# Two-layer hybrid of masked attention, gated state-space scan and windowed pooling

A Trainium2 kernel in Tile, and a series of changes to it. Each change is traced through the code, then its result is given.

Weights stream from DRAM into five `wr` tiles; ScalarE copies each half into a rounded `wh` tile (six slots), VectorE writes the remainder into `wl` (five slots), and TensorE uses three products per output and `k` slice of a weight half. Most blocks of matmuls fill a two-bank `psg` tile, and a generator such as `post_q`, `post_xs` or `post_z` evacuates and processes it in steps that `tick()` advances between matmul groups. Generators order themselves through keys in `done`, while accesses to the same tile are ordered by tracked dependencies. At the end of each layer, eight output blocks are accumulated over eight mix tiles, their squares are summed through a matmul with `ones`, and the residual is added.

## The inputs

The reference program's inputs, by name, type and shape:

~~~text
x: float32 [1, 256, 2048]
meta_tokens: float32 [16, 2048]
pre_norm_w: float32 [2, 2048]
post_norm_w: float32 [2, 2048]
w_in: float32 [2, 2048, 10864]
pool_w: float32 [2, 4, 256, 256]
pool_scale: float32 [2, 1024]
conv_w: float32 [2, 4, 3072]
conv_b: float32 [2, 3072]
dt_bias: float32 [2, 32]
a_log: float32 [2, 32]
d_skip: float32 [2, 32]
ssd_norm_w: float32 [2, 2048]
w_out: float32 [2, 4096, 2048]
~~~

## The kernel

This version passes the check below. Parts that the changes do not touch are left out, as marked.

~~~python
import math
from contextlib import ExitStack
import numpy as np
import concourse.bass as bass
import concourse.tile as tile
from concourse import mybir
from concourse._compat import with_exitstack
F32 = mybir.dt.float32
F32R = mybir.dt.float32r
AF = mybir.ActivationFunctionType
OP = mybir.AluOpType
AX = mybir.AxisListType
PSUM = bass.MemoryType.PSUM
DRAM = bass.MemoryType.DRAM
P = 128
T = 272
NM = 16
DM = 2048
EPS = 1e-6
NEG = -1.0e30
SEG = ((16, 144, 0, 144), (144, 272, 144, 416))
NCONV = 24
PRE, POST, CW, CB, NW, PSC, DSK = 0, 16, 32, 128, 152, 168, 176
MSK = 192
NPAR = 193
# ... lines 26 to 32 left out
        def add(kind, i, s0, s1=None):
            s1 = s0 + P if s1 is None else s1
            b.append((kind, i, (s0, s1)))
# ... lines 36 to 57 left out
PLAN = Plan()
QSIDE = ("q", "ag", "z", "pg")
RAWB, HIB = 5, 6
UPDG = (1, 3, 5, 7)
SQV = ((), (3, 6))
PVW = (2, 2, 2, 3)
IQW = 2
PLQ = 1
MY = 27
PNY, PGY = 2, 3
VY = 2
XY = 2
LEAD = (
    {(): "f0 s f1", (0, 1): "f2", (0, 2): "f3 f4", (1, 0): "f5", (1, 3): "f6", (2, 1): "f7"},
    {(): "u1 u3 u5 u7 u0 f0 f1", (0, 3): "u2", (1, 0): "f2 f3 u4", (2, 0): "f4", (3, 0): "f5 u6", (4, 0): "f6",
     (5, 0): "f7"},
)
RY = 4
HY = 2
BY = 1
I32 = mybir.dt.int32
RSQ = float(0x5F1FF800)
K1, K2 = 0.703952253, 2.38924456
KF = 0.375 * K1
Q = (-4.0961533, 6.848241, -6.055245, 3.6124318)
KQ = 0.76395603
@with_exitstack
def hybrid(ctx: ExitStack, tc: tile.TileContext, I, out, dbg=None, layers=2):
    nc = tc.nc
    dbg = dbg or {}
    const = ctx.enter_context(tc.tile_pool(name="const", bufs=1))
    slots = ctx.enter_context(tc.tile_pool(name="slots", bufs=1))
    wraw = ctx.enter_context(tc.tile_pool(name="wraw", bufs=RAWB))
    wsp = ctx.enter_context(tc.tile_pool(name="wsp", bufs=HIB))
    pr = ctx.enter_context(tc.tile_pool(name="pr", bufs=9))
    wk = ctx.enter_context(tc.tile_pool(name="wk", bufs=1))
    sm = ctx.enter_context(tc.tile_pool(name="sm", bufs=2))
    psg = ctx.enter_context(tc.tile_pool(name="psg", bufs=2, space=PSUM))
    psa = ctx.enter_context(tc.tile_pool(name="psa", bufs=4, space=PSUM))
    dram = ctx.enter_context(tc.tile_pool(name="dram", bufs=1, space=DRAM))
    ctx.enter_context(tc.manual_schedule())
    V, A, G, TE = nc.vector, nc.scalar, nc.gpsimd, nc.tensor
    def pair(name):
        return pr.tile([P, 2, T], F32, name=name, tag="pair")
    def aux(name):
        return psa.tile([P, 512], F32, name=name, tag="a")
    def rep8(ap):
        return bc(ap[:, None, :], [ap.shape[0], 8, 16])
    def by8(ap):
        return ap.rearrange("p (e s) -> p e s", e=8)
    def dump(name, ap):
        if name in dbg:
            nc.gpsimd.dma_start(dbg[name], ap)
    def bc(ap, shape):
        return ap.to_broadcast(shape)
    gens = []
    def spawn(g, delay=0):
        gens.append([delay, g])
    def tick():
        for e in list(gens):
            if e[0] > 0:
                e[0] -= 1
                continue
            try:
                e[0] = (next(e[1]) or 1) - 1
            except StopIteration:
                gens.remove(e)
    blocks = PLAN.blocks
    nblk = len(blocks)
    NLEAD = 2
# ... lines 128 to 148 left out
    def load(upto):
        while lpos[0] < min(upto, len(seq)):
            kind, l, b, q = seq[lpos[0]]
            n = P if kind == "m" else 256
            src = {"m": I["wm"], "i": I["wi"], "o": I["wo"], "p": I["plw"]}[kind]
            src = src[l, q] if kind == "m" else src[l, b] if kind == "p" else src[l, b, q]
            r = wraw.tile([P, src.shape[1], n], F32, name=f"wr{lpos[0]}", tag="wr")
            nc.sync.dma_start(r, src)
            raws[lpos[0]] = r
            lpos[0] += 1
    def split(j, jl=None):
        jl = j - 1 if jl is None else jl
        while hpos[0] < min(j, len(hseq)):
            i = hpos[0]
            w, h = hseq[i]
            load(w + RAWB)
            r = raws[w]
            hi = wsp.tile([P, 2, r.shape[2]], F32R, name=f"wh{i}", tag="wh", bufs=HIB)
            A.copy(hi, r[:, 2 * h:2 * h + 2])
            his[i] = hi
            hpos[0] += 1
        while opos[0] < min(jl, len(hseq)):
            i = opos[0]
            w, h = hseq[i]
            r = raws[w]
            lo = wsp.tile([P, 2, r.shape[2]], F32R, name=f"wl{i}", tag="wl", bufs=HIB - 1)
            V.tensor_tensor(lo, r[:, 2 * h:2 * h + 2], his[i].bitcast(F32), op=OP.subtract)
            los[i] = lo
            if h or seq[w][0] == "p":
                raws.pop(w)
            opos[0] += 1
    def gemm_h(outs, u, half, c0, first, last):
        split(cur[0] + HIB)
        hi, lo = his.pop(cur[0]), los.pop(cur[0])
        cur[0] += 1
        for c, o in enumerate(outs):
            t1 = c0[c] if isinstance(c0, tuple) else c0
            o = o[:, t1:T]
            for k2 in range(2):
                k = 2 * half + k2
                w_h, w_l = hi[:, k2, c * P:(c + 1) * P], lo[:, k2, c * P:(c + 1) * P]
                TE.matmul(o, w_h, u[:, 0, k, t1:T], start=first and k == 0, stop=False)
                TE.matmul(o, w_h, u[:, 1, k, t1:T], start=False, stop=False)
                TE.matmul(o, w_l, u[:, 0, k, t1:T], start=False, stop=last and k == 3)
    def gemm_q(outs, u, c0, first, last):
        for half in range(2):
            gemm_h(outs, u, half, c0, first, last)
    def gemm_e(outs, u, c0, between):
        w = []
        split(cur[0] + HIB)
        for _ in range(2):
            w.append((his.pop(cur[0]), los.pop(cur[0])))
            cur[0] += 1
        for c, o in enumerate(outs):
            for k in range(4):
                w_h, w_l = (x[:, k % 2, c * P:(c + 1) * P] for x in w[k // 2])
                TE.matmul(o[:, c0:T], w_h, u[:, 0, k, c0:T], start=False, stop=False)
                TE.matmul(o[:, c0:T], w_h, u[:, 1, k, c0:T], start=False, stop=False)
                TE.matmul(o[:, c0:T], w_l, u[:, 0, k, c0:T], start=False, stop=k == 3)
            between(c)
    def gemm_t(outs, m, first, last):
        for half in range(2):
            split(cur[0] + HIB)
            hi, lo = his.pop(cur[0]), los.pop(cur[0])
            cur[0] += 1
            for b, o in enumerate(outs):
                for k2 in range(2):
                    k = 2 * half + k2
                    m_h, m_l = (m[:, i, k, NM + b * P:NM + (b + 1) * P] for i in range(2))
                    TE.matmul(o, m_h, hi[:, k2], start=first and k == 0, stop=False)
                    TE.matmul(o, m_l, hi[:, k2], start=False, stop=False)
                    TE.matmul(o, m_h, lo[:, k2], start=False, stop=last and k == 3)
    def rsqrt_g(y, v, t):
        G.tensor_scalar(y.bitcast(I32), v.bitcast(I32), -0.5, RSQ, op0=OP.mult, op1=OP.add)
        G.tensor_tensor(t, y, y, op=OP.mult)
        G.tensor_tensor(t, t, v, op=OP.mult)
        G.tensor_scalar(t, t, -1.0, K2, op0=OP.mult, op1=OP.add)
        G.tensor_tensor(y, y, t, op=OP.mult)
        G.tensor_tensor(t, y, y, op=OP.mult)
        G.tensor_tensor(v, t, v, op=OP.mult)
        G.tensor_scalar(t, v, K1 ** 4, -10.0 / 3 * K1 * K1, op0=OP.mult, op1=OP.add)
        G.tensor_tensor(t, t, v, op=OP.mult)
        G.tensor_scalar(t, t, KF, 5.0 * KF, op0=OP.mult, op1=OP.add)
        G.tensor_tensor(y, y, t, op=OP.mult)
    def rsqrt_v(y, v, w, p):
        V.tensor_scalar(y.bitcast(I32), v.bitcast(I32), -0.5, RSQ, op0=OP.mult, op1=OP.add)
        V.tensor_tensor(w, y, y, op=OP.mult)
        V.tensor_tensor(w, w, v, op=OP.mult)
        V.scalar_tensor_tensor(p, w, Q[0], w, op0=OP.add, op1=OP.mult)
        V.scalar_tensor_tensor(p, p, Q[1], w, op0=OP.add, op1=OP.mult)
        V.scalar_tensor_tensor(p, p, Q[2], w, op0=OP.add, op1=OP.mult)
        V.scalar_tensor_tensor(y, p, Q[3], y, op0=OP.add, op1=OP.mult)
    warm = const.tile([P, 1], F32, name="warm")
    V.memset(warm, 0.0)
    A.activation(warm, warm, AF.Copy)
    par = const.tile([P, 2, NPAR], F32, name="par")
    hs = [slots.tile([P, 8, T], F32, name=f"x{i}", tag=f"S{4 + i}") for i in range(2)]
    def load_x(eng, i, k):
        eng.dma_start(hs[i // 2][:, 4 * (i % 2) + k:4 * (i % 2) + k + 2], I["xT"][i, :, k:k + 2])
    def load_half(i, h):
        if not h:
            raws[i] = wraw.tile([P, 4, 256 if i else P], F32, name=f"wr{i}", tag="wr")
        src = I["wi"][0, i - 1, 0] if i else I["wm"][0, 0]
        nc.sync.dma_start(raws[i][:, 2 * h:2 * h + 2], src[:, 2 * h:2 * h + 2])
        lpos[0] = max(lpos[0], i + 1)
# ... lines 254 to 267 left out
    for i in range(2):
        t = const.tile([P, 2, 16 + T], F32, name=f"xpad{i}")
        G.memset(t[:, :, 0:16], 0.0)
        xpad.append(t)
    ikh = const.tile([P, 2, T], F32R, name="ikh")
    ikl = const.tile([P, 2, T], F32R, name="ikl")
    G.memset(ikh.bitcast(F32), 0.0)
    G.memset(ikl.bitcast(F32), 0.0)
    cst = const.tile([P, 3, P], F32, name="cst")
    ident, tri, tri8 = (cst[:, i] for i in range(3))
    ones_r = const.tile([P, P], F32R, name="ones")
    ones = ones_r.bitcast(F32)
    G.memset(ones, 1.0)
    dtc = const.tile([P, 2, 2, 32], F32, name="dtc")
    pfix = const.tile([P, 4, 16], F32, name="pfix")
    xpi, xpdone = [0], set()
    def next_xpad():
        n = xpi[0]
        xpi[0] += 1
        while n > 1 and n - 2 not in xpdone:
            yield 1
        return xpad[n % 2], n
    h1d = dram.tile([4, P, 4, T], F32, name="h1d", tag="h1d")
    SHQ = [i ^ 16 for i in range(32)]
    SHI = [(i ^ 8) if i < 16 else i for i in range(32)]
    NB = (16, P, P)
    TB = ((0, 16), (16, 144), (144, 272))
    def layer(L, hs):
        t0 = 0 if L == 0 else NM
        last = L == layers - 1
        TQ = T - t0
        pa = par[:, L]
        if L == 0:
            SU, SA, SS, SP_ = (0, 1, 2, 3), (4, 5), (6, 7, 8, 9), (10, 11)
        else:
            SU, SA, SS, SP_ = (4, 5, 6, 7), (8, 9), (0, 1, 2, 3), (10, 11)
        SO, SR = (SU[0], SU[1]), (SU[2], SU[3])
        done = set()
        def until(key):
            while key not in done:
                yield 1
        us = [slots.tile([P, 2, 4, T], F32R, name=f"u{L}_{i}", tag=f"S{SU[i]}") for i in range(4)]
        acc = wk.tile([P, 2, T], F32, name="acc", tag="H")
        def hsl(i):
            return hs[i // 2][:, 4 * (i % 2):4 * (i % 2) + 4]
        def make_u(i, k0, k1):
            h, u = hsl(i), us[i]
            for k in range(k0, k1):
                pw = pa[:, PRE + 4 * i + k:PRE + 4 * i + k + 1]
                A.activation(u[:, 0, k], h[:, k], AF.Copy, scale=pw)
                V.scalar_tensor_tensor(u[:, 1, k], h[:, k], pw, u[:, 0, k].bitcast(F32),
                                       op0=OP.mult, op1=OP.subtract)
        def feed(p):
            make_u(p // 2, 2 * (p % 2), 2 * (p % 2) + 2)
        def square_u(p):
            s = acc if p == 0 else pair(f"sq{L}_{p}")
            A.activation(s, hs[p // 4][:, 2 * (p % 4):2 * (p % 4) + 2], AF.Square)
            if p:
                (V if p in SQV[L] else G).tensor_tensor(acc, acc, s, op=OP.add)
# ... lines 327 to 349 left out
        r = wk.tile([P, T], F32, name=f"r{L}", tag="r")
        rope = wk.tile([P, 4, T], F32, name=f"rope{L}", tag="rope")
        scm = wk.tile([P, 1088], F32, name="scm", tag="yg")
        sc, mb = scm[:, 0:416], scm[:, 432:864]
        ks = wk.tile([P, 4, T], F32R, name="ks", tag="xdt")
        vS = wk.tile([P, 5, 256], F32R, name="vS", tag="xdd")
        vh, vl, v0 = vS[:, 0:2], vS[:, 2:4], vS[:, 4]
        def early():
            nc.sync.dma_start(rope, I["rope"])
            if L == 0:
                nc.sync.dma_start(dtc, I["dtc"])
                nc.sync.dma_start(pfix, I["pfix"])
            nc.sync.dma_start(mb, I["mask"])
        def rope_v(dst, ps, nch, c0, idx):
            b = 2 if idx else 0
            n = T - c0
            t = pair("ropet")
            for i, p_ in enumerate(ps if isinstance(ps, list) else [ps[:, :nch]]):
                p_ = p_[:, None, :] if isinstance(ps, list) else p_
                m = p_.shape[1]
                V.stream_shuffle(t[:, i:i + m, c0:T], p_[:, :, c0:T], SHI if idx else SHQ)
                V.tensor_tensor(dst[:, i:i + m, c0:T], p_[:, :, c0:T], bc(rope[:, b:b + 1, c0:T], [P, m, n]), op=OP.mult)
            G.tensor_tensor(t[:, :nch, c0:T], t[:, :nch, c0:T], bc(rope[:, b + 1:b + 2, c0:T], [P, nch, n]), op=OP.mult)
            G.tensor_tensor(dst[:, :nch, c0:T], dst[:, :nch, c0:T], t[:, :nch, c0:T], op=OP.add)
        def dump_m(name, ap):
            if name in dbg:
                nc.gpsimd.dma_start(dbg[name][:, :, t0:], ap[:, :, t0:])
        def evac_r(dst, ps, nch, c0):
            V.tensor_tensor(dst, ps[:, :nch, c0:T], bc(r[:, None, c0:T], [P, nch, T - c0]), op=OP.mult)
        iw = wk.tile([P, 2, 16], F32, name="iw", tag="iw")
        dt = wk.tile([P, 3, 32], F32, name="dt", tag="dt")
        cs = wk.tile([P, 3, 32], F32, name="cs", tag="cs")
        wd = wk.tile([P, 2, 32], F32, name="wd", tag="wd")
        dec = wk.tile([P, 32], F32, name="dec", tag="dec")
        csd = dram.tile([32, T], F32, name=f"csd{L}", tag=f"csd{L}")
        def post_misc(ps):
# ... lines 386 to 401 left out
            dx = sm.tile([P, 3, 48], F32, name="dx", tag="dx", bufs=1)
# ... lines 403 to 413 left out
            def st(name):
                return sm.tile([P, 3, 32], F32, name=name, tag=name, bufs=1)
            h_ = [wk.tile([P, n], F32, name="dtw", tag=tag) for n, tag in ((256, "bt"), (T, "cbm"))]
            n_, w_, z_, z2 = (t[:, o:o + 96].rearrange("p (b h) -> p b h", b=3) for t in h_ for o in (0, 96))
            x_, p_ = st("sx"), st("sp")
            ae = sm.tile([P, 1, 32], F32, name="ae", tag="ae", bufs=1)
# ... lines 420 to 457 left out
            cst_ = pr.tile([32, T], F32, name="csT", tag="pair")
# ... lines 459 to 465 left out
        mixA = [slots.tile([P, 2, 4, T], F32R, name=f"mixA{L}_{i}", tag=f"S{s}") for i, s in enumerate(SA)]
        mixS, mixP = [None] * 4, []
        def mix_out(mix, f, c0, n):
            m, c = mix
            A.copy(m[:, 0, c:c + n, c0:T], f)
            V.tensor_tensor(m[:, 1, c:c + n, c0:T], f, m[:, 0, c:c + n, c0:T].bitcast(F32), op=OP.subtract)
        def post_iq(i, ps):
# ... lines 473 to 477 left out
            qh = pr.tile([P, 2, T], F32R, name="iqh", tag="pair")
            A.copy(qh[:, :, NM:], qr[:, :, NM:])
            yield 1
            ql = pr.tile([P, 2, T], F32R, name="iql", tag="pair")
# ... lines 482 to 520 left out
            if i == 3:
                dump(f"sc{L}", sc)
                V.tensor_tensor(sc, sc, mb[:, 0:416], op=OP.add)
                for it in range(8):
                    for _, _, m0, m1 in SEG:
                        m8 = sm.tile([P, 8], F32, name="m8", tag="m8", bufs=4)
# ... lines 527 to 529 left out
                V.tensor_scalar(sc, sc, -2.0e38, NEG, op0=OP.is_gt, op1=OP.mult)
                V.tensor_tensor(mb[:, 0:416], mb[:, 0:416], sc, op=OP.add)
                dump(f"mb{L}", mb)
                done.add("mb")
        def post_k(i, ps):
            kT = kv_["k"] = wk.tile([P, 2, T], F32, name="kT", tag="H")
            rope_v(kT, ps, 2, 0, False)
            done.add(("ev", "k", i))
            yield 2
            A.copy(ks[:, 0:2], kT)
            yield 1
            V.tensor_tensor(ks[:, 2:4], kT, ks[:, 0:2].bitcast(F32), op=OP.subtract)
            done.add("k")
        def post_v(i, ps):
            vt = pair("vt")
            evac_r(vt, ps, 2, 0)
            done.add(("ev", "v", i))
            vr = pair("vr")
            for c in range(2):
                A.copy(by8(vr[:, c, 0:128]), rep8(vt[:, c, 0:16]))
            yield VY
            pv = aux("pv")
            pv2 = aux("pv2")
            for c in range(2):
                TE.transpose(pv2[:, c * P:c * P + P], vr[:, c, 0:128], ident)
                for b in range(2):
                    TE.transpose(pv[:, b * 256 + c * P:b * 256 + c * P + P], vt[:, c, 16 + P * b:16 + P * b + P], ident)
            pvb = pv.rearrange("p (b d) -> p b d", b=2)
            msk = pa[:, MSK:MSK + 1]
# ... lines 559 to 561 left out
            V.scalar_tensor_tensor(v0[64:96], pv2[64:96, 0:256], msk[64:96], v0[64:96].bitcast(F32),
                                   op0=OP.mult, op1=OP.subtract)
            V.tensor_tensor(vl, pvb, vh.bitcast(F32), op=OP.subtract)
            done.add("v")
        att = {}
        kv_ = {}
        pTs = {}
        def head(i, c, qr, qs, ot):
            kv = (2 * i + c) // 4
            kT = kv_["k"]
            lg = pr.tile([P, 432], F32, name="lg", tag="pair")
            pl = aux("pl")
            TE.matmul(pl[:, 0:144], qr[:, c, 16:144], kT[:, kv, 0:144], start=True, stop=True)
            TE.matmul(pl[:, 144:416], qs[:, 0, c], ks[:, kv], start=True, stop=False)
            TE.matmul(pl[:, 144:416], qs[:, 0, c], ks[:, 2 + kv], start=False, stop=False)
            TE.matmul(pl[:, 144:416], qs[:, 1, c], ks[:, kv], start=False, stop=True)
            segs = [(0, 144, P), (144, 416, P)]
            if t0 == 0:
                TE.matmul(pl[0:16, 416:432], qr[:, c, 0:16], kT[:, kv, 0:16], start=True, stop=True)
                segs.append((416, 432, 16))
            SC = 128.0 ** -0.5
            V.scalar_tensor_tensor(lg[:, 0:416], pl[:, 0:416], SC, mb[:, 0:416], op0=OP.mult, op1=OP.add)
            if t0 == 0:
                V.scalar_tensor_tensor(lg[0:16, 416:432], pl[0:16, 416:432], SC, mb[0:16, 416:432],
                                       op0=OP.mult, op1=OP.add)
            nm = [sm.tile([P, 1], F32, name="nm", tag=f"nm{j}") for j in range(len(segs))]
            su = [sm.tile([P, 1], F32, name="su", tag=f"su{j}") for j in range(len(segs))]
# ... lines 589 to 596 left out
            lr = pr.tile([P, 3, 128], F32, name="lr", tag="pair")
# ... lines 598 to 611 left out
            if c == 0:
                pTs[i] = slots.tile([P, 2176], F32R, name="pT", tag=f"S{SP_[i % 2]}")
# ... lines 614 to 650 left out
        def post_q(i, ps):
            qr = pair("qr")
            rope_v(qr, ps, 2, t0, False)
            done.add(("ev", "q", i))
            ot = pair("ot")
            att[i] = ot
            yield 2
            for s in ("k", "v"):
                yield from until(s)
            qs = pr.tile([P, 2, 2, 128], F32R, name="qs", tag="pair")
            A.copy(qs[:, 0], qr[:, :, 144:272])
            yield 1
            V.tensor_tensor(qs[:, 1], qr[:, :, 144:272], qs[:, 0].bitcast(F32), op=OP.subtract)
            yield 1
            yield from until(f"p{i - 1}_1" if i else "mb")
            h0, h1 = head(i, 0, qr, qs, ot), head(i, 1, qr, qs, ot)
            spawn(h0)
            spawn(h1, 2)
        def gate(ps, c0, key):
            g_ = pair("gate")
            evac_r(g_[:, :, c0:T], ps, 2, c0)
            done.add(("ev",) + key)
            yield 1
            A.activation(g_[:, :, c0:T], g_[:, :, c0:T], AF.Silu)
            yield 1
            return g_
        def post_ag(i, ps):
            g_ = yield from gate(ps, t0, ("ag", i))
            yield 1
            yield from until(f"o{i}")
            ot = att.pop(i)
            G.tensor_tensor(g_[:, :, t0:T], g_[:, :, t0:T], ot[:, :, t0:T], op=OP.mult)
            yield 1
            dump_m(f"mixA{L}_{i}", g_)
            mix_out((mixA[i // 2], 2 * (i % 2)), g_[:, :, t0:T], t0, 2)
            done.add(f"mixA{i}")
        sd = {}
        def conv(x, dst, ch, n):
            for c in range(2):
                w = pa[:, CW + 4 * ch[c]:CW + 4 * ch[c] + 4]
                A.activation(dst[:, c], x[:, c, 13:13 + T], AF.Identity, scale=w[:, 0:1],
                             bias=pa[:, CB + ch[c]:CB + ch[c] + 1])
            yield 1
            for j in range(1, 4):
                for c in range(2):
                    w = pa[:, CW + 4 * ch[c]:CW + 4 * ch[c] + 4]
                    V.scalar_tensor_tensor(dst[:, c], x[:, c, 13 + j:13 + j + T], w[:, j:j + 1], dst[:, c],
                                           op0=OP.mult, op1=OP.add)
            xpdone.add(n)
            yield 1
            A.activation(dst, dst, AF.Silu)
        def post_xs(i, ps):
            g, j = i // 2, i % 2
            xp, n = yield from next_xpad()
            evac_r(xp[:, :, 16:], ps, 2, 0)
            done.add(("ev", "xs", i))
            yield 1
            if j == 0:
                if g:
                    yield from until(f"y{g - 1}")
                sd[g] = {"x": {}}
            else:
                while g not in sd or 0 not in sd[g]["x"]:
                    yield 1
            s = sd[g]
            x = s["x"][j] = pair("xs")
            yield from conv(xp, x, (4 * g + 2 * j, 4 * g + 2 * j + 1), n)
            xr = pair("xr")
            for c in range(2):
                A.copy(by8(xr[:, c, 0:128]), rep8(x[:, c, 0:16]))
            yield 1
            if j == 0:
                yield from until("cs")
                if g == 0:
                    for a_ in range(4):
                        yield from until(f"mixA{a_}")
                s["xdt"] = wk.tile([P, 3, 8, 64], F32, name="xdt", tag="xdt")
                s["xdd"] = wk.tile([P, 3, 512], F32R, name="xdd", tag="xdd")
                s["csb"] = slots.tile([P, 8, T], F32, name="csb", tag=f"S{SP_[0]}")
                nc.sync.dma_start(s["csb"], csd[8 * g:8 * g + 8].rearrange("h t -> (h t)").partition_broadcast(P)
                                    .rearrange("p (h t) -> p h t", h=8))
                s["yg"] = wk.tile([P, 4, T], F32, name="yg", tag="yg")
            else:
                while "yg" not in s:
                    yield 1
            px = aux("px")
            px0 = aux("px0")
            for c in range(2):
                TE.transpose(px0[:, c * P:c * P + P], xr[:, c, 0:128], ident)
                for b in range(2):
                    TE.transpose(px[:, b * 256 + c * P:b * 256 + c * P + P], x[:, c, 16 + b * P:16 + b * P + P], ident)
# ... lines 742 to 752 left out
            for b, d in ((0, x0), (1, x1)):
                G.tensor_tensor(d.rearrange("p (h d) -> p h d", h=4), xdt[:, b, hsl_],
                                bc(wd[:, b, hg:hg + 4].unsqueeze(2), [P, 4, 64]), op=OP.mult)
            yield XY
            h0_, h1_, l1_ = (xdd[:, b, 256 * j:256 * j + 256] for b in range(3))
            A.copy(h0_, x0)
            A.copy(h1_, x1)
            yield 1
            V.tensor_tensor(h0_[32:64], x0[32:64], h0_[32:64].bitcast(F32), op=OP.subtract)
            V.tensor_tensor(l1_, x1, h1_.bitcast(F32), op=OP.subtract)
            done.add(f"xdd{g}_{j}")
        def post_BC(g, ps):
            s = sd[g]
            x = pair("BC")
            bt = wk.tile([P, 3, P], F32R, name="bt", tag="bt")
            xp, n = yield from next_xpad()
            if t0:
                V.tensor_tensor(xp[:, 0, 16:], ps[:, 0, :T], r, op=OP.mult)
                V.tensor_tensor(xp[:, 1, 12 + t0:], ps[:, 1, t0 - 4:T], r[:, t0 - 4:], op=OP.mult)
            else:
                evac_r(xp[:, :, 16:], ps, 2, 0)
            done.add(("ev", "BC", g))
            yield 1
            yield from conv(xp, x, (16 + g, 20 + g), n)
            br = pair("br")[:, 0, 0:128]
            bT, cT = x[:, 0], x[:, 1]
            A.copy(by8(br), rep8(bT[:, 0:16]))
            yield BY
            pb = aux("pb")
            TE.transpose(pb[:, 0:P], br, ident)
            TE.transpose(pb[:, P:2 * P], bT[:, 16:144], ident)
# ... lines 784 to 790 left out
            cbm = wk.tile([P, T], F32, name="cbm", tag="cbm")
# ... lines 792 to 800 left out
            H = wk.tile([P, 2, 8, 64], F32, name="H", tag="H")
# ... lines 802 to 807 left out
            TE.matmul(p1, bt[:, 1], xdd[:, 2], start=False, stop=False)
            TE.matmul(p1, bt[:, 2], xdd[:, 1], start=False, stop=True)
            A.copy(H[:, 0].rearrange("p h d -> p (h d)"), p0)
            G.tensor_tensor(H[:, 1], H[:, 0], bc(dec[:, 8 * g:8 * g + 8].unsqueeze(2), [P, 8, 64]), op=OP.mult)
            csb = s["csb"]
            M = slots.tile([P, 8, T], F32, name="M", tag=f"S{SP_[1]}")
            s["M"], s["C"] = M, cT
            for c in range(4):
                spawn(decay(g, c, M, csb, cbm), c)
            yield 1
            V.tensor_tensor(H[:, 1].rearrange("p h d -> p (h d)"), H[:, 1].rearrange("p h d -> p (h d)"), p1, op=OP.add)
        def decay(g, c, M, csb, cbm):
            hh = slice(2 * c, 2 * c + 2)
            for h in range(2 * c, 2 * c + 2):
                hg = 8 * g + h
                for b in range(2):
                    sl = slice(16 + b * P, 144 + b * P)
                    V.tensor_scalar(M[:, h, sl], csb[:, h, sl], cs[:, 1 + b, hg:hg + 1], 0.0,
                                    op0=OP.subtract, op1=OP.min)
                if t0 == 0:
                    V.tensor_scalar(M[0:16, h, 0:16], csb[0:16, h, 0:16], cs[0:16, 0, hg:hg + 1], 0.0,
                                    op0=OP.subtract, op1=OP.min)
            yield 1
            A.activation(M[:, hh, 16:], M[:, hh, 16:], AF.Exp)
            if t0 == 0:
                A.activation(M[0:16, hh, 0:16], M[0:16, hh, 0:16], AF.Exp)
            for j in range(2):
                A.activation(csb[64 * j:64 * j + 64, 2 * c, 16:], csb[64 * j:64 * j + 64, 2 * c + j, 16:], AF.Exp)
            yield 1
            G.tensor_tensor(M[:, hh, 16:], M[:, hh, 16:], bc(cbm[:, None, 16:], [P, 2, 256]), op=OP.mult)
            if t0 == 0:
                G.tensor_tensor(M[0:16, hh, 0:16], M[0:16, hh, 0:16], bc(cbm[0:16, None, 0:16], [16, 2, 16]),
                                op=OP.mult)
            done.add(f"M{g}_{c}")
        def ssd_y(g, c, yo):
            s = sd[g]
            M, H, csb, xdt, cT = s["M"], s["H"], s["csb"], s["xdt"], s["C"]
            py = aux("py")
            if t0 == 0:
                for j in range(2):
                    h = 2 * c + j
                    TE.matmul(py[64 * j:64 * j + 64, 0:16], xdt[0:16, 0, h], M[0:16, h, 0:16], start=True, stop=True)
            for b in range(2):
                sl = slice(16 + b * P, 144 + b * P)
                for j in range(2):
                    h = 2 * c + j
                    TE.matmul(py[64 * j:64 * j + 64, sl], xdt[:, 1 + b, h], M[:, h, sl], start=True, stop=True)
            ph = aux("ph")
            for b in range(2):
                sl = slice(16 + b * P, 144 + b * P)
                TE.matmul(ph[:, sl], H[:, b, 2 * c:2 * c + 2].rearrange("p h d -> p (h d)"), cT[:, sl],
                          start=True, stop=True)
            V.tensor_tensor(yo[:, c % 2, 16:], ph[:, 16:T], csb[:, 2 * c, 16:], op=OP.mult)
            V.scalar_tensor_tensor(s["yg"][:, c, t0:], s["x"][c // 2][:, c % 2, t0:],
                                   pa[:, DSK + 4 * g + c:DSK + 4 * g + c + 1], py[:, t0:T], op0=OP.mult, op1=OP.add)
        def post_z(i, ps):
            g, j = i // 2, i % 2
            zg = yield from gate(ps, t0, ("z", i))
            s = sd[g]
            yg = s["yg"]
            yo = None
            for c in (2 * j, 2 * j + 1):
                yield from until(f"M{g}_{c}")
                yield 1
                yo = yo or pair("yo")
                ssd_y(g, c, yo)
            yield 1
            V.tensor_tensor(yg[:, 2 * j:2 * j + 2, 16:], yg[:, 2 * j:2 * j + 2, 16:], yo[:, :, 16:], op=OP.add)
            ysl = yg[:, 2 * j:2 * j + 2, t0:]
            V.tensor_tensor(ysl, ysl, zg[:, :, t0:T], op=OP.mult)
            q = pair("ysq")
            A.activation(q[:, :, t0:], ysl, AF.Square)
            G.tensor_tensor(q[:, 0, t0:], q[:, 0, t0:], q[:, 1, t0:], op=OP.add)
            if j == 0:
                s["q"] = q
                done.add(f"q{g}")
                return
            done.add(f"y{g}")
            yield from until(f"q{g}")
            qs = pr.tile([P, 2, T], F32R, name="ysr", tag="pair")
            G.tensor_tensor(qs[:, 0, t0:], q[:, 0, t0:], s["q"][:, 0, t0:], op=OP.add)
            G.tensor_tensor(q[:, 0, t0:], q[:, 0, t0:], s["q"][:, 0, t0:], op=OP.add)
            G.tensor_tensor(qs[:, 1, t0:], q[:, 0, t0:], qs[:, 0, t0:].bitcast(F32), op=OP.subtract)
            yield PNY
            pn = aux("pn")
            for k in range(2):
                TE.matmul(pn[:, t0:T], ones_r, qs[:, k, t0:], start=k == 0, stop=k == 1)
            yield 1
            v = s["q"][:, 0, t0:]
            V.tensor_scalar(v, pn[:, t0:T], 1.0 / 512, EPS, op0=OP.mult, op1=OP.add)
            rg = q[:, 0, t0:]
            rsqrt_g(rg, v, q[:, 1, t0:])
            yield PGY
            for c in range(4):
                V.scalar_tensor_tensor(yg[:, c, t0:], yg[:, c, t0:], pa[:, NW + 4 * g + c:NW + 4 * g + c + 1], rg,
                                       op0=OP.mult, op1=OP.mult)
            dump_m(f"mixS{L}_{g}", yg)
            m = slots.tile([P, 2, 4, T], F32R, name=f"mixS{L}_{g}", tag=f"S{SS[g]}")
            mixS[g] = m
            yield 1
            mix_out((m, 0), yg[:, :, t0:], t0, 4)
            done.add(f"mixS{g}")
        pl_, ys = {}, {}
        def post_pv(i, ps):
            x, n = yield from next_xpad()
            c0 = max(t0 - (2 << i), 0)
            evac_r(x[:, :, 16 + c0:], ps, 2, c0)
            done.add(("ev", "pv", i))
            if i == 0:
                yield from until("y3")
            w = 2 << i
            d, src = 1, x
            while d < w:
                lo = 16 - (w - 2 * d)
                nx = wk.tile([P, 2, 16 + T], F32, name="pw", tag="xdt" if d in (1, 4) else "xdd")
                G.tensor_tensor(nx[:, :, lo:], src[:, :, lo:], src[:, :, lo - d:16 + T - d], op=OP.add)
                src, d = nx, 2 * d
            G.tensor_tensor(src[:, :, 16:32], src[:, :, 16:32], bc(pfix[:, i:i + 1], [P, 2, 16]), op=OP.mult)
            yield PVW[i]
            y = pair("py_")
            V.scalar_tensor_tensor(y, src[:, :, 16:], 1.0 / w, x[:, :, 16:], op0=OP.mult, op1=OP.subtract)
            xpdone.add(n)
            yield 1
            yh = pr.tile([P, 2, T], F32R, name="pyh", tag="pair")
            A.copy(yh, y)
            yield 1
            yl = pr.tile([P, 2, T], F32R, name="pyl", tag="pair")
            V.tensor_tensor(yl, y, yh.bitcast(F32), op=OP.subtract)
            ys[i] = (yh, yl)
            yield 1
            done.add(f"ys{i}")
        def pool_mm(i):
            while f"ys{i}" not in done:
                tick()
            split(cur[0] + HIB)
            hi, lo = his.pop(cur[0]), los.pop(cur[0])
            cur[0] += 1
            yh, yl = ys.pop(i)
            o_ = [aux("ppo") for _ in range(2)]
            for c, o in enumerate(o_):
                for k in range(2):
                    w_h, w_l = (w[:, k, c * P:(c + 1) * P] for w in (hi, lo))
                    TE.matmul(o[:, t0:T], w_h, yh[:, k, t0:], start=k == 0, stop=False)
                    TE.matmul(o[:, t0:T], w_h, yl[:, k, t0:], start=False, stop=False)
                    TE.matmul(o[:, t0:T], w_l, yh[:, k, t0:], start=False, stop=k == 1)
            pl_[i] = o_
        def post_pg(i, ps):
            g_ = yield from gate(ps, t0, ("pg", i))
            if i == 0:
                for s in SP_:
                    mixP.append(slots.tile([P, 2, 4, T], F32R, name=f"mixP{L}_{s}", tag=f"S{s}"))
# ... lines 959 to 966 left out
        post = {"iq": post_iq, "k": post_k, "v": post_v, "q": post_q, "ag": post_ag,
                "xs": post_xs, "BC": post_BC, "z": post_z, "pv": post_pv, "pg": post_pg}
        def banks(ps):
            return ps if isinstance(ps, list) else [ps[:, c] for c in range(2)]
        lead = [psg.tile([P, 2, 512], F32, name=f"g{L}iq{b}", tag="g") for b in range(2)]
        pm = aux(f"gm{L}")
        spawn(g_r())
        def upd(p):
            if L:
                updates[L - 1](p)
                done.add(f"upd{p}")
        def lead_in(*key):
            for w in LEAD[L].get(key, "").split():
                if w == "s":
                    split(3, 3)
                else:
                    {"f": feed, "u": upd}[w[0]](int(w[1]))
# ... lines 984 to 1001 left out
        for kind, i, _ in blocks[NLEAD:]:
# ... lines 1003 to 1011 left out
            else:
# ... lines 1013 to 1015 left out
                ps = psg.tile([P, 2, 512], F32, name=f"g{L}{kind}{i}", tag="g")
# ... lines 1017 to 1028 left out
        ot = [slots.tile([P, 8, T], F32, name=f"o{L}_{i}", tag=f"S{s}") for i, s in enumerate(SO)]
        res = [slots.tile([P, 8, T], F32, name=f"res{L}_{i}", tag=f"S{s}") for i, s in enumerate(SR)]
        acc = wk.tile([P, 2, T], F32, name="acc", tag="H")
        fin = {}
        def post_o(b, ps):
            o = ot[b // 4][:, 2 * (b % 4):2 * (b % 4) + 2]
            s = acc if b == 0 else pair("osq")
            if b < 7:
                A.activation(s[:, :, t0:], ps[:, :, t0:T], AF.Square)
            for c in range(2):
                if b == 7:
                    A.activation(s[:, c, t0:], ps[:, c, t0:T], AF.Square)
                V.tensor_scalar(o[:, c, t0:], ps[:, c, t0:T], pa[:, POST + 2 * b + c:POST + 2 * b + c + 1],
                                KQ * math.sqrt(DM),
                                op0=OP.mult, op1=OP.mult)
                if b == 7 and c == 0:
                    fin["s"] = s
                    yield 0
            if b == 7:
                return
            yield 1
            if b:
                G.tensor_tensor(acc[:, :, t0:], acc[:, :, t0:], s[:, :, t0:], op=OP.add)
            if b == 1:
                for i in range(4):
                    src = I["xT"][i] if L == 0 else h1d[i]
                    nc.sync.dma_start(res[i // 2][:, 4 * (i % 2):4 * (i % 2) + 4, t0:], src[:, :, t0:])
            if b == 6:
                G.tensor_scalar(acc[:, 1, t0:], acc[:, 1, t0:], EPS * DM / P, None, op0=OP.add)
                G.tensor_tensor(acc[:, 0, t0:], acc[:, 0, t0:], acc[:, 1, t0:], op=OP.add)
                yield 3
                fin["pn"] = aux("pno")
                TE.matmul(fin["pn"][:, t0:T], ones, acc[:, 0, t0:], start=True, stop=False)
        for b in range(8):
            ps = psg.tile([P, 2, 512], F32, name=f"go{L}{b}", tag="g")
            for q in range(8):
                m, keys = mixes[q]
                while b == 0 and not all(k in done for k in keys):
                    tick()
                if (b, q) == (7, 7):
                    while gens:
                        tick()
                    last_o = post_o(b, ps)
                    gemm_e(banks(ps), m, t0, lambda c: next(last_o, None))
                    continue
                gemm_q(banks(ps), m, t0, q == 0, q == 7)
                if b == 0 and q == PLQ:
                    pool_mm(3)
                if q == 7:
                    spawn(post_o(b, ps))
                tick()
        pn, s = fin["pn"], fin["s"]
        for k in range(2):
            TE.matmul(pn[:, t0:T], ones, s[:, k, t0:], start=False, stop=(k == 1))
        r2 = wk.tile([P, T], F32, name=f"r2{L}", tag="r")[:, t0:]
        rsqrt_v(r2, pn[:, t0:T], s[:, 0, t0:], acc[:, 0, t0:])
        def upd(p):
            o = ot[p // 4][:, 2 * (p % 4):2 * (p % 4) + 2, t0:]
            h = res[p // 4][:, 2 * (p % 4):2 * (p % 4) + 2, t0:]
            E = G if p in UPDG else V
            if p:
                E.tensor_tensor(o, o, bc(r2[:, None], [P, 2, TQ]), op=OP.mult)
                E.tensor_tensor(o, o, h, op=OP.add)
                return
            for c in range(2):
                V.tensor_tensor(o[:, c], o[:, c], r2, op=OP.mult)
            for c in range(2):
                V.tensor_tensor(o[:, c], o[:, c], h[:, c], op=OP.add)
        if last:
            def step(p, E, op, c0=0, c1=2):
                o, h = (x[p // 4][:, 2 * (p % 4) + c0:2 * (p % 4) + c1, t0:] for x in (ot, res))
                E.tensor_tensor(o, o, bc(r2[:, None], [P, c1 - c0, TQ]) if op == OP.mult else h, op=op)
            def store(p):
                nc.sync.dma_start(out[p // 2, :, 2 * (p % 2):2 * (p % 2) + 2],
                                  ot[p // 4][:, 2 * (p % 4):2 * (p % 4) + 2, NM:])
# ... lines 1104 to 1118 left out
def _pack(inputs):
    f = np.float32
    g = {k: np.asarray(v) for k, v in inputs.items()}
    def tiles(v):
        return np.swapaxes(v.reshape(2, -1, P), 1, 2)
# ... lines 1124 to 1142 left out
    par = par.transpose(1, 0, 2)
    dtc = np.broadcast_to(np.stack([g["dt_bias"], g["a_log"]], axis=1)[None], (P, 2, 2, 32))
    pwr = g["post_norm_w"][1:2]
    plw = g["pool_w"].reshape(2, 4, 2, P, 256).transpose(0, 1, 3, 2, 4)
    cst = np.stack([np.eye(P), np.triu(np.ones((P, P))),
                    np.tile(np.triu(np.ones((16, 16))), (8, 8))], axis=1).astype(f)
    t = np.arange(16)
    pfix = np.stack([(2 << i) / np.minimum(t + 1, 2 << i) for i in range(4)]).astype(f)
    pfix = np.broadcast_to(pfix[None], (P, 4, 16))
    s = np.arange(T)
# ... lines 1153 to 1157 left out
    def rope(half, d):
        inv = np.power(f(500000.0), -(np.arange(half, dtype=f) * f(2.0) / f(2 * half)))
        ang = s.astype(f)[:, None] * inv[None, :]
        c, sn = np.cos(ang).T, np.sin(ang).T
        co, si = np.ones((d, T), f), np.zeros((d, T), f)
        co[:half], co[half:2 * half] = c, c
        si[:half], si[half:2 * half] = -sn, sn
        return np.tile(co, (P // d, 1)), np.tile(si, (P // d, 1))
# ... lines 1166 to 1169 left out
def kernel(**inputs):
    import concourse.bacc as _bacc
    from concourse.bass_utils import run_bass_kernel_spmd as _run
    arrays = _pack(inputs)
    nc = _bacc.Bacc("TRN2", target_bir_lowering=False, num_devices=1)
    aps = {k: nc.dram_tensor(k, v.shape, F32, kind="ExternalInput").ap() for k, v in arrays.items()}
    out = nc.dram_tensor("outT", (4, P, 4, T - NM), F32, kind="ExternalOutput").ap()
    with tile.TileContext(nc) as tc:
        hybrid(tc, aps, out)
    r = _run(nc, [arrays], core_ids=[0])
    o = r.results[0]["outT"]
    return np.ascontiguousarray(o.transpose(3, 0, 2, 1).reshape(T - NM, DM))[None]
~~~

## The check

Each version is built for the chip and then run in the instruction-level simulator with its race detector on. The run must end, and the outputs must be finite and agree with the reference within bounds. A version can fail by a data race (a PSUM bank conflict among them), a semaphore race, a deadlock, NaN or inf, wrong values, a read of memory that it has not written, or a refusal by the build. The simulator fills memory that was never written with NaN and refuses most reads of bytes that still belong to an earlier tile. Tile gives a tile its slot at its first write; tiles of one tag take their slots in the order in which the code first writes them, while other ready work may be reordered; a deadlock over slots is found when the kernel is built.

## Change 1, to the kernel above

~~~diff
--- before.py
+++ after.py
@@ -193,19 +193,6 @@
     def gemm_q(outs, u, c0, first, last):
         for half in range(2):
             gemm_h(outs, u, half, c0, first, last)
-    def gemm_e(outs, u, c0, between):
-        w = []
-        split(cur[0] + HIB)
-        for _ in range(2):
-            w.append((his.pop(cur[0]), los.pop(cur[0])))
-            cur[0] += 1
-        for c, o in enumerate(outs):
-            for k in range(4):
-                w_h, w_l = (x[:, k % 2, c * P:(c + 1) * P] for x in w[k // 2])
-                TE.matmul(o[:, c0:T], w_h, u[:, 0, k, c0:T], start=False, stop=False)
-                TE.matmul(o[:, c0:T], w_h, u[:, 1, k, c0:T], start=False, stop=False)
-                TE.matmul(o[:, c0:T], w_l, u[:, 0, k, c0:T], start=False, stop=k == 3)
-            between(c)
     def gemm_t(outs, m, first, last):
         for half in range(2):
             split(cur[0] + HIB)
@@ -831,8 +818,7 @@
             A.activation(M[:, hh, 16:], M[:, hh, 16:], AF.Exp)
             if t0 == 0:
                 A.activation(M[0:16, hh, 0:16], M[0:16, hh, 0:16], AF.Exp)
-            for j in range(2):
-                A.activation(csb[64 * j:64 * j + 64, 2 * c, 16:], csb[64 * j:64 * j + 64, 2 * c + j, 16:], AF.Exp)
+            A.activation(csb[:, hh, 16:], csb[:, hh, 16:], AF.Exp)
             yield 1
             G.tensor_tensor(M[:, hh, 16:], M[:, hh, 16:], bc(cbm[:, None, 16:], [P, 2, 256]), op=OP.mult)
             if t0 == 0:
@@ -1035,16 +1021,15 @@
             s = acc if b == 0 else pair("osq")
             if b < 7:
                 A.activation(s[:, :, t0:], ps[:, :, t0:T], AF.Square)
+            else:
+                for c in range(2):
+                    A.activation(s[:, c, t0:], ps[:, c, t0:T], AF.Square)
             for c in range(2):
-                if b == 7:
-                    A.activation(s[:, c, t0:], ps[:, c, t0:T], AF.Square)
                 V.tensor_scalar(o[:, c, t0:], ps[:, c, t0:T], pa[:, POST + 2 * b + c:POST + 2 * b + c + 1],
                                 KQ * math.sqrt(DM),
                                 op0=OP.mult, op1=OP.mult)
-                if b == 7 and c == 0:
-                    fin["s"] = s
-                    yield 0
             if b == 7:
+                fin["s"] = s
                 return
             yield 1
             if b:
@@ -1065,18 +1050,15 @@
                 m, keys = mixes[q]
                 while b == 0 and not all(k in done for k in keys):
                     tick()
-                if (b, q) == (7, 7):
-                    while gens:
-                        tick()
-                    last_o = post_o(b, ps)
-                    gemm_e(banks(ps), m, t0, lambda c: next(last_o, None))
-                    continue
                 gemm_q(banks(ps), m, t0, q == 0, q == 7)
                 if b == 0 and q == PLQ:
                     pool_mm(3)
                 if q == 7:
                     spawn(post_o(b, ps))
-                tick()
+                if (b, q) != (7, 7):
+                    tick()
+        while gens:
+            tick()
         pn, s = fin["pn"], fin["s"]
         for k in range(2):
             TE.matmul(pn[:, t0:T], ones, s[:, k, t0:], start=False, stop=(k == 1))
~~~

The change drops `gemm_e` for `gemm_q` plus a final drain of `gens`, and makes `decay` exponentiate both heads of `csb` in place. Two things are to be checked: whether `csb[:, 2 * c]` holds head `2 * c + 1`'s decay in partitions 64 to 127 when `ssd_y` reads it, and whether `fin["s"]` and `fin["pn"]` are set before the closing matmuls into `pn`.

The DMA into `s["csb"]` uses `partition_broadcast(P)`, so `csb[:, h]` carries head h's row of `csd` on all 128 partitions. The new line `A.activation(csb[:, hh, 16:], csb[:, hh, 16:], AF.Exp)` works in place on heads 2c and 2c+1. Partitions 64 to 127 of `csb[:, 2 * c]` therefore hold head 2c's decay, and no line brings head 2c+1's there.

In `ssd_y` the stationary operand `H[:, b, 2 * c:2 * c + 2].rearrange("p h d -> p (h d)")` has 2 × 64 columns, so rows 64 to 127 of `ph` belong to head 2c+1. `V.tensor_tensor(yo[:, c % 2, 16:], ph[:, 16:T], csb[:, 2 * c, 16:], op=OP.mult)` scales them by head 2c's factor. The plane `csb[:, 2c+1]` is exponentiated and never read afterwards.

`fin["pn"]` gets its `start=True` matmul from `post_o(6)` during block 7, and the drain runs `post_o(7)` through `fin["s"] = s` before `pn, s = fin["pn"], fin["s"]`. That place holds. Every odd head's state term still carries another head's finite decay, so the values are wrong.

Verdict: it gives wrong values.

Result: the version gave wrong values.

~~~text
output 0 (1, 256, 2048): relative error 8.018e-02 (under 2e-2 is asked for); farthest at (0, 131, 76): -0.6977698802947998 for 1.2174818515777588
~~~

## Change 2, to the kernel above

~~~diff
--- before.py
+++ after.py
@@ -193,19 +193,6 @@
     def gemm_q(outs, u, c0, first, last):
         for half in range(2):
             gemm_h(outs, u, half, c0, first, last)
-    def gemm_e(outs, u, c0, between):
-        w = []
-        split(cur[0] + HIB)
-        for _ in range(2):
-            w.append((his.pop(cur[0]), los.pop(cur[0])))
-            cur[0] += 1
-        for c, o in enumerate(outs):
-            for k in range(4):
-                w_h, w_l = (x[:, k % 2, c * P:(c + 1) * P] for x in w[k // 2])
-                TE.matmul(o[:, c0:T], w_h, u[:, 0, k, c0:T], start=False, stop=False)
-                TE.matmul(o[:, c0:T], w_h, u[:, 1, k, c0:T], start=False, stop=False)
-                TE.matmul(o[:, c0:T], w_l, u[:, 0, k, c0:T], start=False, stop=k == 3)
-            between(c)
     def gemm_t(outs, m, first, last):
         for half in range(2):
             split(cur[0] + HIB)
@@ -811,12 +798,12 @@
             G.tensor_tensor(H[:, 1], H[:, 0], bc(dec[:, 8 * g:8 * g + 8].unsqueeze(2), [P, 8, 64]), op=OP.mult)
             csb = s["csb"]
             M = slots.tile([P, 8, T], F32, name="M", tag=f"S{SP_[1]}")
-            s["M"], s["C"] = M, cT
+            s["M"] = M
             for c in range(4):
-                spawn(decay(g, c, M, csb, cbm), c)
+                spawn(decay(g, c, M, csb, cbm, cT), c)
             yield 1
             V.tensor_tensor(H[:, 1].rearrange("p h d -> p (h d)"), H[:, 1].rearrange("p h d -> p (h d)"), p1, op=OP.add)
-        def decay(g, c, M, csb, cbm):
+        def decay(g, c, M, csb, cbm, cT):
             hh = slice(2 * c, 2 * c + 2)
             for h in range(2 * c, 2 * c + 2):
                 hg = 8 * g + h
@@ -831,17 +818,17 @@
             A.activation(M[:, hh, 16:], M[:, hh, 16:], AF.Exp)
             if t0 == 0:
                 A.activation(M[0:16, hh, 0:16], M[0:16, hh, 0:16], AF.Exp)
-            for j in range(2):
-                A.activation(csb[64 * j:64 * j + 64, 2 * c, 16:], csb[64 * j:64 * j + 64, 2 * c + j, 16:], AF.Exp)
+            A.activation(csb[:, hh, 16:], csb[:, hh, 16:], AF.Exp)
             yield 1
             G.tensor_tensor(M[:, hh, 16:], M[:, hh, 16:], bc(cbm[:, None, 16:], [P, 2, 256]), op=OP.mult)
             if t0 == 0:
                 G.tensor_tensor(M[0:16, hh, 0:16], M[0:16, hh, 0:16], bc(cbm[0:16, None, 0:16], [16, 2, 16]),
                                 op=OP.mult)
+            V.tensor_tensor(csb[:, hh, 16:], csb[:, hh, 16:], bc(cT[:, None, 16:], [P, 2, 256]), op=OP.mult)
             done.add(f"M{g}_{c}")
-        def ssd_y(g, c, yo):
+        def ssd_y(g, c):
             s = sd[g]
-            M, H, csb, xdt, cT = s["M"], s["H"], s["csb"], s["xdt"], s["C"]
+            M, H, csb, xdt = s["M"], s["H"], s["csb"], s["xdt"]
             py = aux("py")
             if t0 == 0:
                 for j in range(2):
@@ -851,13 +838,10 @@
                 sl = slice(16 + b * P, 144 + b * P)
                 for j in range(2):
                     h = 2 * c + j
-                    TE.matmul(py[64 * j:64 * j + 64, sl], xdt[:, 1 + b, h], M[:, h, sl], start=True, stop=True)
-            ph = aux("ph")
-            for b in range(2):
-                sl = slice(16 + b * P, 144 + b * P)
-                TE.matmul(ph[:, sl], H[:, b, 2 * c:2 * c + 2].rearrange("p h d -> p (h d)"), cT[:, sl],
-                          start=True, stop=True)
-            V.tensor_tensor(yo[:, c % 2, 16:], ph[:, 16:T], csb[:, 2 * c, 16:], op=OP.mult)
+                    TE.matmul(py[64 * j:64 * j + 64, sl], xdt[:, 1 + b, h], M[:, h, sl], start=True, stop=False)
+                for j in range(2):
+                    h = 2 * c + j
+                    TE.matmul(py[64 * j:64 * j + 64, sl], H[:, b, h], csb[:, h, sl], start=False, stop=True)
             V.scalar_tensor_tensor(s["yg"][:, c, t0:], s["x"][c // 2][:, c % 2, t0:],
                                    pa[:, DSK + 4 * g + c:DSK + 4 * g + c + 1], py[:, t0:T], op0=OP.mult, op1=OP.add)
         def post_z(i, ps):
@@ -865,14 +849,11 @@
             zg = yield from gate(ps, t0, ("z", i))
             s = sd[g]
             yg = s["yg"]
-            yo = None
             for c in (2 * j, 2 * j + 1):
                 yield from until(f"M{g}_{c}")
                 yield 1
-                yo = yo or pair("yo")
-                ssd_y(g, c, yo)
-            yield 1
-            V.tensor_tensor(yg[:, 2 * j:2 * j + 2, 16:], yg[:, 2 * j:2 * j + 2, 16:], yo[:, :, 16:], op=OP.add)
+                ssd_y(g, c)
+            yield 1
             ysl = yg[:, 2 * j:2 * j + 2, t0:]
             V.tensor_tensor(ysl, ysl, zg[:, :, t0:T], op=OP.mult)
             q = pair("ysq")
@@ -884,9 +865,9 @@
                 return
             done.add(f"y{g}")
             yield from until(f"q{g}")
+            G.tensor_tensor(q[:, 0, t0:], q[:, 0, t0:], s["q"][:, 0, t0:], op=OP.add)
             qs = pr.tile([P, 2, T], F32R, name="ysr", tag="pair")
-            G.tensor_tensor(qs[:, 0, t0:], q[:, 0, t0:], s["q"][:, 0, t0:], op=OP.add)
-            G.tensor_tensor(q[:, 0, t0:], q[:, 0, t0:], s["q"][:, 0, t0:], op=OP.add)
+            G.tensor_copy(qs[:, 0, t0:], q[:, 0, t0:])
             G.tensor_tensor(qs[:, 1, t0:], q[:, 0, t0:], qs[:, 0, t0:].bitcast(F32), op=OP.subtract)
             yield PNY
             pn = aux("pn")
@@ -1035,9 +1016,10 @@
             s = acc if b == 0 else pair("osq")
             if b < 7:
                 A.activation(s[:, :, t0:], ps[:, :, t0:T], AF.Square)
+            else:
+                for c in range(2):
+                    A.activation(s[:, c, t0:], ps[:, c, t0:T], AF.Square)
             for c in range(2):
-                if b == 7:
-                    A.activation(s[:, c, t0:], ps[:, c, t0:T], AF.Square)
                 V.tensor_scalar(o[:, c, t0:], ps[:, c, t0:T], pa[:, POST + 2 * b + c:POST + 2 * b + c + 1],
                                 KQ * math.sqrt(DM),
                                 op0=OP.mult, op1=OP.mult)
@@ -1065,18 +1047,15 @@
                 m, keys = mixes[q]
                 while b == 0 and not all(k in done for k in keys):
                     tick()
-                if (b, q) == (7, 7):
-                    while gens:
-                        tick()
-                    last_o = post_o(b, ps)
-                    gemm_e(banks(ps), m, t0, lambda c: next(last_o, None))
-                    continue
                 gemm_q(banks(ps), m, t0, q == 0, q == 7)
                 if b == 0 and q == PLQ:
                     pool_mm(3)
                 if q == 7:
                     spawn(post_o(b, ps))
-                tick()
+                if (b, q) != (7, 7):
+                    tick()
+        while gens:
+            tick()
         pn, s = fin["pn"], fin["s"]
         for k in range(2):
             TE.matmul(pn[:, t0:T], ones, s[:, k, t0:], start=False, stop=(k == 1))
~~~

The change scales `csb` by `cT` in `decay`, accumulates the state term into `py`, copies `q` into `qs`, and replaces `gemm_e` with `gemm_q` and a drain. Two things are to be checked: whether each `start=True` matmul into `py` leaves every unfinished sum in its bank intact, and whether `csb` and `H[:, 1]` hold their final values when `ssd_y` reads them.

`py` is one `aux` tile, [128, 512] F32, which is one 2 KiB bank. For each `b`, head `j` = 0 starts on partitions 0 to 63 and `j` = 1 on 64 to 127; then the two state matmuls add with `start=False`. The Trainium skill ("PSUM — Partial Sum Buffer") says that a starting matmul clears written-bits, not data, over its bank and only the 32-partition quadrants it writes. The start for `j` = 1 thus leaves the open sum of `j` = 0 alone. When `b` = 1 starts, the sums in columns 16 to 143 are closed, as are columns 0 to 15, so losing bits costs nothing.

`decay` issues the exponential of `csb`, then the product with `cT`, then `done.add(f"M{g}_{c}")`; `post_z` waits for that key before `ssd_y`. `post_BC` spawns the decays and does `yield 1`, so its add of `p1` into `H[:, 1]` comes one tick later. The first decay needs three ticks to set its key. Both operands are final, and all 128 partitions of `csb[:, h]` hold head h's factor times C, matching `H[:, b, h]`.

Verdict: it passes the check.

Result: the version passed the check.

## Change 3, to the kernel above

~~~diff
--- before.py
+++ after.py
@@ -193,19 +193,6 @@
     def gemm_q(outs, u, c0, first, last):
         for half in range(2):
             gemm_h(outs, u, half, c0, first, last)
-    def gemm_e(outs, u, c0, between):
-        w = []
-        split(cur[0] + HIB)
-        for _ in range(2):
-            w.append((his.pop(cur[0]), los.pop(cur[0])))
-            cur[0] += 1
-        for c, o in enumerate(outs):
-            for k in range(4):
-                w_h, w_l = (x[:, k % 2, c * P:(c + 1) * P] for x in w[k // 2])
-                TE.matmul(o[:, c0:T], w_h, u[:, 0, k, c0:T], start=False, stop=False)
-                TE.matmul(o[:, c0:T], w_h, u[:, 1, k, c0:T], start=False, stop=False)
-                TE.matmul(o[:, c0:T], w_l, u[:, 0, k, c0:T], start=False, stop=k == 3)
-            between(c)
     def gemm_t(outs, m, first, last):
         for half in range(2):
             split(cur[0] + HIB)
@@ -1035,16 +1022,15 @@
             s = acc if b == 0 else pair("osq")
             if b < 7:
                 A.activation(s[:, :, t0:], ps[:, :, t0:T], AF.Square)
+            else:
+                for c in range(2):
+                    A.activation(s[:, c, t0:], ps[:, c, t0:T], AF.Square)
             for c in range(2):
-                if b == 7:
-                    A.activation(s[:, c, t0:], ps[:, c, t0:T], AF.Square)
                 V.tensor_scalar(o[:, c, t0:], ps[:, c, t0:T], pa[:, POST + 2 * b + c:POST + 2 * b + c + 1],
                                 KQ * math.sqrt(DM),
                                 op0=OP.mult, op1=OP.mult)
-                if b == 7 and c == 0:
-                    fin["s"] = s
-                    yield 0
             if b == 7:
+                fin["s"] = s
                 return
             yield 1
             if b:
@@ -1065,18 +1051,15 @@
                 m, keys = mixes[q]
                 while b == 0 and not all(k in done for k in keys):
                     tick()
-                if (b, q) == (7, 7):
-                    while gens:
-                        tick()
-                    last_o = post_o(b, ps)
-                    gemm_e(banks(ps), m, t0, lambda c: next(last_o, None))
-                    continue
                 gemm_q(banks(ps), m, t0, q == 0, q == 7)
                 if b == 0 and q == PLQ:
                     pool_mm(3)
                 if q == 7:
                     spawn(post_o(b, ps))
-                tick()
+                if (b, q) != (7, 7):
+                    tick()
+        while gens:
+            tick()
         pn, s = fin["pn"], fin["s"]
         for k in range(2):
             TE.matmul(pn[:, t0:T], ones, s[:, k, t0:], start=False, stop=(k == 1))
~~~

The change removes `gemm_e`, runs the last output block through `gemm_q`, spawns its `post_o` whole, and drains `gens` afterwards. Two things are to be checked: whether `fin["pn"]` has its `start=True` matmul and `fin["s"]` both squared halves before the closing matmuls read them, and whether each `split` in that last block finds `wh` and `wl` slots whose readers were already issued.

`post_o(6)` is spawned after block 6's last `gemm_q` and takes its first step in the tick there. The tick after (7, 0) issues its additions into `acc` and reaches `yield 3`; the tick after (7, 3) issues the matmul of `ones` and `acc[:, 0]` with `start=True` into `fin["pn"]`. `post_o(7)` is spawned after (7, 7), where the loop's tick is skipped. `while gens: tick()` then runs it in one step: two Squares write `s[:, 0]` and `s[:, 1]`, two scalings follow, and `fin["s"] = s` is set before the return. The closing matmuls come after the drain with `start=False`, so they add to an open sum and read two written halves.

Each `gemm_h` at index n calls `split(cur[0] + HIB)`, which reaches `wh` n+5 and `wl` n+4. With six and five slots, both take the slot of n-1. The matmuls reading n-1 were issued by the previous `gemm_h`, and `gemm_q` issues the first half's matmuls before its second half calls `split`. No copy or subtract waits for a matmul written behind it.

Verdict: it passes the check.

Result: the version passed the check.

## Change 4, on top of change 2

~~~diff
--- before.py
+++ after.py
@@ -866,19 +866,15 @@
             done.add(f"y{g}")
             yield from until(f"q{g}")
             G.tensor_tensor(q[:, 0, t0:], q[:, 0, t0:], s["q"][:, 0, t0:], op=OP.add)
-            qs = pr.tile([P, 2, T], F32R, name="ysr", tag="pair")
-            G.tensor_copy(qs[:, 0, t0:], q[:, 0, t0:])
-            G.tensor_tensor(qs[:, 1, t0:], q[:, 0, t0:], qs[:, 0, t0:].bitcast(F32), op=OP.subtract)
-            yield PNY
+            yield 2
             pn = aux("pn")
-            for k in range(2):
-                TE.matmul(pn[:, t0:T], ones_r, qs[:, k, t0:], start=k == 0, stop=k == 1)
+            TE.matmul(pn[:, t0:T], ones, q[:, 0, t0:], start=True, stop=True)
             yield 1
             v = s["q"][:, 0, t0:]
             V.tensor_scalar(v, pn[:, t0:T], 1.0 / 512, EPS, op0=OP.mult, op1=OP.add)
             rg = q[:, 0, t0:]
             rsqrt_g(rg, v, q[:, 1, t0:])
-            yield PGY
+            yield 3
             for c in range(4):
                 V.scalar_tensor_tensor(yg[:, c, t0:], yg[:, c, t0:], pa[:, NW + 4 * g + c:NW + 4 * g + c + 1], rg,
                                        op0=OP.mult, op1=OP.mult)
@@ -1023,10 +1019,8 @@
                 V.tensor_scalar(o[:, c, t0:], ps[:, c, t0:T], pa[:, POST + 2 * b + c:POST + 2 * b + c + 1],
                                 KQ * math.sqrt(DM),
                                 op0=OP.mult, op1=OP.mult)
-                if b == 7 and c == 0:
-                    fin["s"] = s
-                    yield 0
             if b == 7:
+                fin["s"] = s
                 return
             yield 1
             if b:
~~~

The change replaces the split `qs` norm matmuls with one F32 matmul of `ones` and `q`, inlines two yields, and sets `fin["s"]` at the end of `post_o(7)`. Two things are to be checked: whether `pn` receives the complete group sum from `q[:, 0]` before `rsqrt_g` overwrites it, and whether `fin["s"]` is set before the code after the drain reads it.

In the `j` = 1 generator, `q[:, 0]` has already received `q[:, 1]`, and `until(f"q{g}")` guarantees that the `j` = 0 generator did the same for `s["q"]`. `G.tensor_tensor(q[:, 0, t0:], q[:, 0, t0:], s["q"][:, 0, t0:], op=OP.add)` joins them, so `q[:, 0]` holds the sum of four squared values per partition. One matmul with `ones`, a [128, 128] F32 view set to 1.0, sums 4 × 128 = 512 channels, which the factor `1.0 / 512` expects. Being single, it carries `start=True, stop=True`.

The overwrite is held by data: `V.tensor_scalar` reads `pn` to make `v`, and the first line of `rsqrt_g` reads `v` before it writes `rg = q[:, 0, t0:]`. The matmul must have finished reading `q` by then. `v` reuses `s["q"]`, whose last reader, the joining add, fed that same matmul. The literal yields 2 and 3 equal `PNY` and `PGY`.

`post_o(7)` has no yield on its path now. The first tick of `while gens` issues both Squares and both scalings, and sets `fin["s"]`. `pn, s = fin["pn"], fin["s"]` stands after that loop, so it finds the key.

Verdict: it passes the check.

Result: the version passed the check.
